# A transformer stack with several attention mixers and gated feed-forward blocks

A Trainium2 kernel in Tile, and a series of changes to it. Each change is traced through the code, then its result is given.

Weights stream from HBM through a ring of six `w` tiles; ScalarE copies each unit of up to 1024 columns into a `hi` part, VectorE writes the remainder into `lo`, and TensorE forms each product from three matmuls into PSUM tiles tagged `mm`. Each matmul row ends in `tick`, which advances every generator in `aux` by one step, prepares one more unit unless `last` or `quiet` is set and, by `rate` credits, advances the attention generator `heads` in `side`. `first` starts a layer before its norm factor is known: it multiplies unnormalised columns plus a bias column, then scales the product by `self.y`. In the mixers, `qk` normalises queries and keys into a shared `ar2` tile, and in `swa_mixer` and `fox_mixer` its `then` callback hands head pairs to `attend`. Tile gives slots to tiles at first write and orders each access after the earlier accesses in the code, so the order in which the generators issue their instructions decides what each read finds.

## The inputs

The reference program's inputs, by name, type and shape:

~~~text
x: float32 [1, 256, 1024]
c: float32 [1, 1024]
ada_w: float32 [1, 1024, 6144]
ada_b: float32 [1, 6144]
norm1_g: float32 [1, 1024]
w_in: float32 [1, 1024, 4096]
q_norm_g: float32 [1, 64]
k_norm_g: float32 [1, 64]
rel_bias: float32 [32, 8]
pool_w: float32 [1, 4, 128, 128]
pool_scale: float32 [1, 512]
w_branch_attn: float32 [1, 512, 1024]
w_branch_pool: float32 [1, 512, 1024]
w_out: float32 [1, 1024, 1024]
norm2_g: float32 [1, 1024]
w_up: float32 [1, 1024, 5632]
conv_w: float32 [1, 3, 5632]
conv_b: float32 [1, 5632]
w_down: float32 [1, 2816, 1024]
c_2: float32 [1, 1024]
ada_w_2: float32 [2, 1024, 9216]
ada_b_2: float32 [2, 9216]
norm_g_2: float32 [2, 3, 1024]
ffn_w13_2: float32 [2, 2, 1024, 5632]
ffn_w2_2: float32 [2, 2, 2816, 1024]
rel_bias_2: float32 [32, 16]
swa_w_in_2: float32 [1, 1024, 1536]
swa_w_out_2: float32 [1, 1024, 1024]
swa_q_g_2: float32 [1, 64]
swa_k_g_2: float32 [1, 64]
swa_sink_2: float32 [1, 16]
fox_w_in_2: float32 [1, 1024, 3088]
fox_w_out_2: float32 [1, 1024, 1024]
fox_b_f_2: float32 [1, 16]
fox_q_g_2: float32 [1, 64]
fox_k_g_2: float32 [1, 64]
~~~

## The kernel

This version passes the check below. Parts that the changes do not touch are left out, as marked.

~~~python
from collections import deque
from contextlib import ExitStack
import numpy as np
import concourse.bass as bass
from concourse import mybir
F32 = mybir.dt.float32
F32R = mybir.dt.float32r
AF = mybir.ActivationFunctionType
ALU = mybir.AluOpType
AX = mybir.AxisListType
P = 128
S = 256
D = 1024
KT = 8
DFF = 2816
FT = 22
EPS = 1e-6
NEG = -1e30
W1 = S + 2
RING = 6
UNITS = 5
POOL_WINDOWS = (2, 4, 8, 16)
_SM = [
# ... lines 24 to 27 left out
_CS = [("ident", 128), ("flip", 128), ("tri", 256), ("mask", 256), ("inv", 64)]
_OH = 766
def _cols(spec):
    at, out = 0, {}
    for n, w in spec:
        out[n] = (at, at + w)
        at += w
    return out, at
SMC, NSM = _cols(_SM)
CSC, NCS = _cols(_CS)
class K:
    def __init__(self, ctx, tc, a, out):
        self.tc, self.nc, self.a, self.out = tc, tc.nc, a, out
        ctx.enter_context(tc.manual_schedule())
        PS = bass.MemoryType.PSUM
        ep = lambda name, bufs=1, **k: ctx.enter_context(tc.tile_pool(name=name, bufs=bufs, **k))
# ... lines 44 to 70 left out
    def add_w(self, src, cols, cuts):
        self.items.append(dict(kind="w", src=src, cols=cols, cuts=cuts))
    def add_ada(self, pair, k, mode):
        self.items.append(dict(kind="ada", src=self.a["ada1" if pair < 3 else "ada2"][pair if pair < 3 else pair - 3, k],
                               cols=2048, pair=pair, k=k, mode=mode))
    def pump(self):
        while self.n_dma < len(self.items) and (self.n_dma < RING or self.items[self.n_dma - RING].get("done")):
            it = self.items[self.n_dma]
            if self.n_dma in self.hooks:
                self.hooks.pop(self.n_dma)()
            t = self.wr.tile([P, 2048], F32, name=f"w{self.n_dma}", tag="w")
            self.nc.sync.dma_start(t[:, : it["cols"]], it["src"])
            it["tile"] = t
            self.n_dma += 1
    def prep_one(self, force=False):
        if self.n_prep >= len(self.items):
            return False
        self.pump()
        it = self.items[self.n_prep]
        if "tile" not in it:
            return False
        if it["kind"] == "ada":
            if it["k"] == 0 and self.deferred and not force:
                return False
            self.ada(it)
            it["done"] = True
            self.n_prep += 1
            self.pump()
            return True
        if self.n_unit >= self.used + UNITS:
            return False
        j = it.setdefault("at", 0)
        lo_c, hi_c = it["cuts"][j], it["cuts"][j + 1]
        n = hi_c - lo_c
        hi = self.sp.tile([P, 1024], F32R, name=f"h{self.n_unit}", tag="uh")
        lo = self.sp.tile([P, 1024], F32R, name=f"l{self.n_unit}", tag="ul")
        src = it["tile"][:, lo_c:hi_c]
        self.nc.scalar.copy(hi[:, :n], src)
        self.lows.append((lo[:, :n], src, hi[:, :n], it if j + 2 == len(it["cuts"]) else {}))
        self.ready.append((hi, lo, n))
        self.n_unit += 1
        it["at"] = j + 1
        if j + 2 == len(it["cuts"]):
            self.n_prep += 1
        self.pump()
        return True
    def low_halves(self):
        todo, self.lows = self.lows, []
        for lo, src, hi, it in todo:
            self.nc.vector.tensor_tensor(lo, src, hi.bitcast(F32), op=ALU.subtract)
            it["done"] = True
    def prep(self, n=1):
        self.low_halves()
        while n and self.prep_one():
            self.low_halves()
            n -= 1
    def unit(self):
        while not self.ready:
            assert self.prep_one(True), "the stream stands still"
        if len(self.lows) >= len(self.ready):
            self.low_halves()
        return self.ready.popleft()
    def tick(self, last=False):
        self.aux_step()
        if not (last or self.quiet):
            self.low_halves()
            self.prep_one()
        self.credit = self.credit + self.rate if self.side else 0.0
        while self.credit >= 1:
            self.credit -= 1
            self.side_step()
    def side_step(self):
        while self.side:
            try:
                next(self.side[0])
                return True
            except StopIteration:
                self.side.popleft()
        return False
    def aux_step(self):
        for g in list(self.aux):
            if next(g, self) is self:
                self.aux.remove(g)
    def flush_side(self):
        while self.aux or self.side:
            self.aux_step()
            self.side_step()
    def soon(self, g):
        if next(g, self) is not self:
            self.aux.append(g)
    def run_deferred(self, now=False):
        todo, self.deferred = self.deferred, []
        for it in todo:
            it[0] -= 1
            if it[0] < 0 or now:
                it[1]()
            else:
                self.deferred.append(it)
    def sm(self, name, j=0, w=1):
        lo = SMC[name][0] + j
        return self.smt[:, lo : lo + w]
    def cs(self, name, lo=0, hi=None):
        b, e = CSC[name]
        return self.cst[:, b + lo : e if hi is None else b + hi]
    def ptile(self, tag, bufs=1, cols=512, name=None):
        return self.ps.tile([P, cols], F32, name=name or tag, tag=tag, bufs=bufs)
    def mm(self):
        t = self.ps.tile([P, 2, 512], F32, name="mm", tag="mm", bufs=2)
        return t[:, :, :S], [t[:, 0, :S], t[:, 1, :S]]
    def mm_wide(self):
        t = self.ps.tile([P, 2, 512], F32, name="mm", tag="mm", bufs=2)
        return t, [t[:, 0, :W1], t[:, 1, :W1]]
    def wtile(self, shape, tag, bufs, dt=F32):
        return self.wk.tile(shape, dt, name=tag, tag=tag, bufs=bufs)
    def split(self, hi, lo, src):
        self.nc.scalar.copy(hi, src)
        self.soon(self.low(hi, lo, src))
    def low(self, hi, lo, src):
        yield
        self.nc.vector.tensor_tensor(lo, src, hi.bitcast(F32), op=ALU.subtract)
# ... lines 191 to 228 left out
    def ada_done(self, p):
# ... lines 230 to 242 left out
        mod = self.cp.tile([P, 16], F32, name=f"mod{p}", tag=f"mod{p}")
        bias = self.sm("adab", p * 16, 16) if p < 3 else self.sm("adab2", (p - 3) * 16, 16)
        nc.vector.tensor_tensor(mod, tr.rearrange("p (b j) -> p b j", j=32)[:, :, 0], bias, op=ALU.add)
        for i in range(2):
# ... lines 247 to 259 left out
            if what == "a":
                g32 = self.cp.tile([P, 8], F32, name=f"g32{p}", tag=f"g32{p}{i}")
# ... lines 262 to 266 left out
    def square(self, n):
        nc = self.nc
        sq = self.wtile([P, S], "sq", 3)
        nc.scalar.activation(sq, self.x[n], AF.Square)
        if n == 0:
            self.nacc = self.wtile([P, S], "nacc", 1)
            self.sq0 = sq
        elif n == 1:
            nc.vector.tensor_tensor(self.nacc, self.sq0, sq, op=ALU.add)
        else:
            nc.vector.tensor_tensor(self.nacc, self.nacc, sq, op=ALU.add)
    def factor(self, n):
        nc = self.nc
        a = self.mods[self.key + ("a",)][:, n : n + 1]
        hh, hl = self.hs[n]
        nc.scalar.activation(hh[:, :S], self.x[n], AF.Identity, scale=a)
        nc.vector.scalar_tensor_tensor(hl[:, :S], self.x[n], a, hh[:, :S].bitcast(F32), op0=ALU.mult, op1=ALU.subtract)
    def fresh(self, key):
        nc = self.nc
        self.key = key
        hh = self.hp.tile([P, KT, W1], F32R, name="hh", tag="hh")
        hl = self.hp.tile([P, KT, W1], F32R, name="hl", tag="hl")
        self.hs = [(hh[:, n], hl[:, n]) for n in range(KT)]
        b = self.mods[key + ("b",)].unsqueeze(2).broadcast_to([P, KT, 2])
        nc.scalar.copy(hh[:, :, S:], b)
        nc.vector.tensor_tensor(hl[:, :, S:], b, hh[:, :, S:].bitcast(F32), op=ALU.subtract)
    def warm(self):
        self.nc.scalar.activation(self.junk, self.ones[:, :1], AF.Abs_reciprocal_sqrt)
    def rstd(self):
        nc = self.nc
        eps = 1024 * EPS
        ss = self.ptile("S", 2)[:, :S]
        nc.tensor.matmul(ss, self.ones, self.nacc, start=True, stop=True)
        y = self.wtile([P, S], "ny", 1)
        nc.scalar.activation(y, ss, AF.Abs_reciprocal_sqrt, bias=self.eps)
        t = self.wtile([P, S], "nu", 1)
        nc.vector.scalar_tensor_tensor(t, y, -0.5, y, op0=ALU.mult, op1=ALU.mult)
        nc.vector.scalar_tensor_tensor(t, ss, eps, t, op0=ALU.add, op1=ALU.mult)
        nc.vector.scalar_tensor_tensor(y, t, 1.5, y, op0=ALU.add, op1=ALU.mult)
        return y
    def norm(self, y, lo=0, hi=KT):
        nc = self.nc
        a, b = self.mods[self.key + ("a",)], self.mods[self.key + ("b",)]
        ts = {}
        for n in range(lo, hi + 1):
            if n < hi:
                ts[n] = self.wtile([P, S], "nt", 3)
                nc.vector.scalar_tensor_tensor(ts[n], self.x[n], a[:, n : n + 1], y, op0=ALU.mult, op1=ALU.mult)
                nc.scalar.activation(self.hs[n][0][:, :S], ts[n], AF.Identity, bias=b[:, n : n + 1])
            if n > lo:
                m = n - 1
                nc.vector.scalar_tensor_tensor(self.hs[m][1][:, :S], ts[m], b[:, m : m + 1], self.hs[m][0][:, :S].bitcast(F32),
                                               op0=ALU.add, op1=ALU.subtract)
        self.h = [(u[:, :S], v[:, :S]) for u, v in self.hs]
    def first(self, i):
        self.run_deferred()
        wide, outs = self.mm_wide()
        if i == 0:
            self.prep(1)
        self.ws(outs, self.hs[:4], stop=False)
        hi, lo, n = self.unit()
        self.ws(outs, self.hs[4:6], start=False, stop=False, unit=(hi[:, :512], lo[:, :512], 512), used=0)
        if i == 0:
            self.y = self.rstd()
            self.prep(1)
        self.ws(outs, self.hs[6:], start=False, unit=(hi[:, 512:], lo[:, 512:], 512))
        if i == 1:
            self.norm(self.y)
            self.quiet = False
        z = self.wtile([P, 2, S], "qn", 2)
        bw = self.wtile([P, 2], "bw", 2)
        self.nc.vector.tensor_copy(bw, wide[:, :, S])
        self.nc.vector.tensor_tensor(z, wide[:, :, :S], self.y.unsqueeze(1).broadcast_to([P, 2, S]), op=ALU.mult)
        return z, bw
    def ws(self, outs, xs, start=True, stop=True, wide=256, unit=None, base=0, used=1):
        hi, lo, n = unit or self.unit()
        rows = n // wide
        assert rows == len(xs)
        for r in range(rows):
            xh, xl = xs[r]
            for j, o in enumerate(outs):
                c = r * wide + base + j * P
                a, z = start and r == 0, stop and r == rows - 1
                self.nc.tensor.matmul(o, hi[:, c : c + P], xh, start=a, stop=False)
                self.nc.tensor.matmul(o, hi[:, c : c + P], xl, start=False, stop=False)
                self.nc.tensor.matmul(o, lo[:, c : c + P], xh, start=False, stop=z)
            if r == rows - 1:
                self.used += used
            self.tick(stop and r == rows - 1)
    def xs(self, outs, xs, start=True, stop=True):
        hi, lo, n = self.unit()
        rows = n // 256
        for r in range(rows):
            xh, xl = xs[r]
            wh, wl = hi[:, r * 256 : r * 256 + 256], lo[:, r * 256 : r * 256 + 256]
            for j, o in enumerate(outs):
# ... lines 363 to 367 left out
            if r == rows - 1:
                self.used += 1
            self.tick(stop and r == rows - 1)
    def proj(self, how):
        self.run_deferred()
        both, outs = self.mm()
        how(outs, self.h[:4], stop=False)
        how(outs, self.h[4:], start=False)
        return both
    def ffn(self, gate, after, conv=False):
        nc = self.nc
        ar = [self.ar.tile([P, 8, 2, S], F32R, name=f"g{i}", tag=f"ar{i}") for i in range(3)]
        gh = lambda i: (ar[i // 8][:, i % 8, 0, :], ar[i // 8][:, i % 8, 1, :])
        for i in range(FT):
            if i < 2:
                self.soon((self.conv_act if conv else self.act)(i, gh(i), *self.first(i)))
            else:
                self.soon((self.conv_act if conv else self.act)(i, gh(i), self.proj(self.ws)))
        for j in range(4):
            _, outs = self.mm()
            us = [4, 4, 4, 4, 3, 3]
            at = 0
            for n, u in enumerate(us):
# ... lines 391 to 396 left out
                else:
# ... lines 398 to 400 left out
                    after(j)
    def act(self, i, dst, z, bw=None):
        nc = self.nc
        s = self.wtile([P, 384], "p", 6)[:, :S]
# ... lines 405 to 416 left out
        nc.vector.tensor_tensor(dst[1], s, dst[0].bitcast(F32), op=ALU.subtract)
    def conv_act(self, i, dst, z, bw=None):
        nc = self.nc
        if bw is not None:
            for j in range(2):
                nc.scalar.activation(z[:, j], z[:, j], AF.Identity, bias=bw[:, j : j + 1])
        ys = []
        for j in range(2):
            u = j * FT + i
            y = self.wtile([P, 384], "p", 6)[:, :S]
            nc.scalar.activation(y, z[:, j], AF.Identity, bias=self.sm("cb", u), scale=self.sm("cw", 3 * u + 2))
            ys.append(y)
        yield
        for j in range(2):
            w = self.sm("cw", 3 * (j * FT + i), 3)
            for d in (1, 2):
                nc.vector.scalar_tensor_tensor(ys[j][:, d:], z[:, j, : S - d], w[:, 2 - d : 3 - d], ys[j][:, d:],
                                               op0=ALU.mult, op1=ALU.add)
        yield
        yield
# ... lines 437 to 439 left out
        yield
        nc.vector.tensor_tensor(s, s, v, op=ALU.mult)
        yield
        nc.scalar.copy(dst[0], s)
        yield
        nc.vector.tensor_tensor(dst[1], s, dst[0].bitcast(F32), op=ALU.subtract)
    def resid(self, outs, j, gate):
        g = self.mods[gate]
        for i in range(2):
            n = 2 * j + i
            self.nc.vector.scalar_tensor_tensor(self.x[n], outs[i], g[:, n : n + 1], self.x[n], op0=ALU.mult, op1=ALU.add)
    def to_norm(self, key):
        def f(j):
            if j == 0:
                self.fresh(key)
            if j == 1:
                self.warm()
            for n in (2 * j, 2 * j + 1):
                self.square(n)
            for n in (2 * j, 2 * j + 1):
                self.factor(n)
        return f
    def to_out(self, j):
        for n in (2 * j, 2 * j + 1):
            self.nc.sync.dma_start(self.out[n * P : n * P + P, :], self.x[n])
    def qk(self, both, dst, gains, then=None, by="ident"):
        nc = self.nc
        sq = self.wtile([P, 2, 256], "qn", 2)
        nc.scalar.activation(sq, both, AF.Square)
        yield
        r = self.wtile([P, 8], "r8", 2)
        nc.vector.tensor_reduce(r, sq.rearrange("p t (h d) -> p (t h) d", d=64), axis=AX.X, op=ALU.add)
        nc.vector.tensor_scalar(r, r, 64 * EPS, None, op0=ALU.add)
        nc.gpsimd.tensor_tensor(r, r, self.mhalf, op=ALU.pow)
        yield
        yield
        yield
        qn = self.wtile([P, 2, 256], "qn", 2)
        for t in range(2):
            nc.vector.tensor_tensor(qn[:, t].rearrange("p (h d) -> p h d", d=64), both[:, t].rearrange("p (h d) -> p h d", d=64),
                                    r[:, 4 * t : 4 * t + 4].unsqueeze(2).broadcast_to([P, 4, 64]), op=ALU.mult)
        yield
        yield
        yield
        yield
        ps = self.ptile("T")
        for j in range(2):
            for t in range(2):
                nc.tensor.transpose(ps[:, j * 256 + t * P : j * 256 + t * P + P], qn[:, t, j * P : j * P + P], self.cs(by))
        for d, g in zip(dst, gains):
            nc.scalar.activation(d, ps.rearrange("p (j s) -> p j s", j=2), AF.Identity, scale=g)
        if then is not None:
            then()
    def attend(self, pairs):
        self.pairs.extend(pairs)
        if not self.side:
            self.side.append(self.heads())
    def heads(self):
        one = two = None
        while self.pairs or one or two:
            pr = self.pairs.popleft() if self.pairs else None
            if pr is not None:
                self.scores(pr)
            if one is not None:
                self.scale(one)
            if pr is not None or one is not None:
                yield
            if pr is not None:
                self.soften(pr)
            if two is not None:
                self.turn(two, 0)
            if pr is not None or two is not None:
                yield
            if two is not None:
                self.turn(two, 1)
                yield
                self.values(two)
                self.n_done += 1
                yield
            one, two = pr, one
    def need(self, n):
        while self.n_done < n:
            self.aux_step()
            self.side_step()
        while self.aux:
            self.aux_step()
    def scores(self, pr):
        nc = self.nc
        pr["s"] = []
        for i in range(2):
            ps = self.ptile("S", 2)
            nc.tensor.matmul(ps[:, 0:128], pr["qT"][:, 0:128], pr["kz"][i][:, 0:128], start=True, stop=True, skip_group_check=True)
            nc.tensor.matmul(ps[:, 128:384], pr["qT"][:, 128:256], pr["kz"][i], start=True, stop=True, skip_group_check=True)
            pr["s"].append(ps)
    def soften(self, pr):
        nc = self.nc
        st = self.wtile([P, 3, 2, 2], "st", 4)
        pr["st"], pr["p"] = st, []
        sink = pr.get("sink")
        for i in range(2):
            ps = pr["s"][i]
            p = self.wtile([P, 384], "p", 6)
            b0, b1 = pr["bias"][i](p)
            init = 3e38 if sink is None else self.nsink[:, sink[i] : sink[i] + 1]
            nc.vector.tensor_tensor_reduce(p[:, 0:128], ps[:, 0:128], b0, -1.0, init, ALU.add, ALU.min, st[:, 0, i, 0:1])
            nc.vector.tensor_tensor_reduce(p[:, 128:384], ps[:, 128:384], b1, -1.0, init, ALU.add, ALU.min, st[:, 0, i, 1:2])
# ... lines 546 to 553 left out
    def scale(self, pr):
        nc = self.nc
        st = pr["st"]
        if pr.get("sink") is not None:
            nc.vector.tensor_tensor(st[:, 1], st[:, 1], st[:, 2], op=ALU.add)
        nc.vector.reciprocal(st[:, 1], st[:, 1])
        for i, p in enumerate(pr["p"]):
            nc.vector.tensor_scalar(p[:, 0:128], p[:, 0:128], st[:, 1, i, 0:1], None, op0=ALU.mult)
            nc.vector.tensor_scalar(p[:, 128:384], p[:, 128:384], st[:, 1, i, 1:2], None, op0=ALU.mult)
    def turn(self, pr, i):
        nc = self.nc
        p = pr["p"][i]
        ps = self.ptile("T")
        for j in range(3):
            nc.tensor.transpose(ps[:, j * P : j * P + P], p[:, j * P : j * P + P], self.cs(pr["by"]))
        pt = self.wtile([P, 384], "pt", 2)
        nc.scalar.copy(pt, ps[:, :384])
        pr.setdefault("pt", []).append(pt)
    def values(self, pr):
        nc = self.nc
        o = self.ptile("O")
        for i in range(2):
            nc.tensor.matmul(o[64 * i : 64 * i + 64, 0:256], pr["v"][i][:, 0], pr["pt"][i][:, 0:256],
                             start=True, stop=False, skip_group_check=True)
        for i in range(2):
            nc.tensor.matmul(o[64 * i : 64 * i + 64, 128:256], pr["v"][i][:, 1], pr["pt"][i][:, 256:384],
                             start=False, stop=True, skip_group_check=True)
        self.split(*pr["dst"], o[:, :S])
    def toeplitz(self, rel, rows, oh, name):
        nc = self.nc
        h = rel.shape[-1]
        ps = self.ptile("T")
        nc.tensor.matmul(ps[:h, :383], rel[:33], oh[:33], start=True, stop=True)
        t = self.wtile([P, 384], "pt", 2)
        nc.vector.tensor_copy(t[:h, :383], ps[:h, :383])
        scr = self.dr.tile([h, 383], F32, name=name)
        nc.gpsimd.dma_start(scr, t[:h, :383])
        return scr
    def load_bias(self, dst, scr, h):
        s = scr[:]
        self.nc.gpsimd.dma_start(dst, bass.AP(tensor=s.tensor, offset=s.offset, ap=[[1, P], [383, h], [1, S]]))
    def setup(self):
        nc, a = self.nc, self.a
        cp = self.cp
        self.smt = cp.tile([P, NSM], F32, name="smt")
        nc.sync.dma_start(self.smt, a["small"])
        self.x = []
        xt = self.xp.tile([P, KT, S], F32, name="xt")
        nc.sync.dma_start(xt, a["x"])
        self.x = [xt[:, n, :] for n in range(KT)]
        self.cst = cp.tile([P, NCS], F32, name="cst")
        self.ones = cp.tile([P, P], F32, name="ones")
        nc.vector.memset(self.ones, 1.0)
        self.mhalf = cp.tile([P, 8], F32, name="mhalf")
        nc.vector.memset(self.mhalf, -0.5)
        self.eps = cp.tile([P, 1], F32, name="eps")
        nc.vector.memset(self.eps, 1024 * EPS)
        self.junk = cp.tile([P, 1], F32, name="junk")
        self.acc = cp.tile([P, 2048], F32, name="acc")
        self.modacc = cp.tile([P, 512], F32, name="modacc")
        self.cact = cp.tile([P, 16], F32, name="cact")
        nc.scalar.activation(self.cact, self.sm("c", 0, 16), AF.Silu)
        self.crep = []
        for i in range(2):
            t = cp.tile([P, 8, 32], F32, name=f"crep{i}")
            nc.vector.tensor_copy(t, self.cact[:, 8 * i : 8 * i + 8].unsqueeze(2).broadcast_to([P, 8, 32]))
            self.crep.append(t)
        self.nsink = cp.tile([P, 16], F32, name="nsink")
        nc.vector.tensor_scalar(self.nsink, self.sm("sink", 0, 16), -1.0, None, op0=ALU.mult)
        self.kg = {}
        for n in ("kg", "skg", "fkg"):
            t = cp.tile([P, 2], F32, name=f"{n}2")
# ... lines 626 to 630 left out
    def load_consts(self):
        nc = self.nc
        nc.sync.dma_start(self.cst, self.a["consts"])
        self.oh = self.ar.tile([P, _OH], F32, name="oh", tag="ar0")
        nc.sync.dma_start(self.oh[:33], self.a["onehot"])
    def biases(self):
        self.scr1 = self.toeplitz(self.sm("rb", 0, 8), 33, self.oh[:, 0:383], "scr1")
        self.scr2 = self.toeplitz(self.sm("rb2", 0, 16), 33, self.oh[:, 383:766], "scr2")
    def block1_mixer(self, key, gate, after):
        nc = self.nc
        ar1 = self.ar.tile([P, 16, S], F32R, name="b1b", tag="ar1")
        at = [(ar1[:, 2 * i], ar1[:, 2 * i + 1]) for i in range(4)]
        pl = [(ar1[:, 8 + 2 * i], ar1[:, 9 + 2 * i]) for i in range(4)]
        ar2 = self.ar.tile([P, 16, S], F32, name="b1c", tag="ar2")
        for g in range(2):
# ... lines 646 to 650 left out
            if g == 0:
                self.biases()
                ar0 = self.ar.tile([P, 16, S], F32, name="b1a", tag="ar0")
# ... lines 654 to 681 left out
        mt = self.ar.tile([P, 2, 8, S], F32R, name="b1m", tag="ar2")
        m = [(mt[:, 0, i], mt[:, 1, i]) for i in range(8)]
        for ch in range(2):
            for src, gt in ((at, sga), (pl, sgp)):
                for np_ in range(2):
                    self.run_deferred()
                    both, outs = self.mm()
                    self.ws(outs, src)
                    n = slice(ch * 4 + np_ * 2, ch * 4 + np_ * 2 + 2)
                    nc.vector.tensor_tensor(gt[:, n], both, gt[:, n], op=ALU.mult)
                    if gt is sgp:
                        nc.vector.tensor_tensor(sga[:, n], sga[:, n], sgp[:, n], op=ALU.add)
                        self.split(mt[:, 0, n], mt[:, 1, n], sga[:, n])
        self.mix_out(m, gate, after, 0)
    def pool(self, outs, i, ext, pl):
        nc = self.nc
        for j in range(2):
            g = 2 * i + j
            w = POOL_WINDOWS[g]
            pt = self.wtile([P, S], "nt", 3)
            nc.scalar.copy(pt, outs[:, j])
            nc.scalar.copy(ext[0][:, 16:], outs[:, j])
            cur, d = 0, 1
            while d < w:
                nc.vector.tensor_tensor(ext[1 - cur][:, 16:], ext[cur][:, 16:], ext[cur][:, 16 - d : 16 - d + S], op=ALU.add)
                cur, d = 1 - cur, 2 * d
            e = ext[cur]
            z = self.wtile([P, S], "ny", 1)
            nc.vector.scalar_tensor_tensor(z, e[:, 16:], 1.0 / w, pt, op0=ALU.mult, op1=ALU.subtract)
            f = self.wtile([P, 16], "f16", 2)
            nc.vector.tensor_tensor(f, e[:, 16:32], self.cs("inv", 16 * g, 16 * g + 16), op=ALU.mult)
            nc.vector.tensor_tensor(z[:, :16], f, pt[:, :16], op=ALU.subtract)
            yield
            yield
            yield
            ps = self.ptile("T")
            nc.tensor.matmul(ps[:, :S], self.sm("poolw", 128 * g, 128), z, start=True, stop=True)
            t = self.wtile([P, S], "nu", 1)
            nc.scalar.activation(t, ps[:, :S], AF.Identity, scale=self.sm("psc", g))
            self.split(*pl[g], t)
            yield
    def tokens(self, v):
        self.nc.scalar.copy(v, self.proj(self.xs))
    def turned(self, i, then):
        nc = self.nc
        z, bw = self.first(i)
        def rest():
            for j in range(2):
                nc.scalar.activation(z[:, j], z[:, j], AF.Identity, bias=bw[:, j : j + 1])
            yield
            yield
            ps = self.ptile("T").rearrange("p (t c) -> p t c", t=2)
            for j in range(2):
                for t in range(2):
                    nc.tensor.transpose(ps[:, t, j * P : j * P + P], z[:, j, t * P : t * P + P], self.cs("ident"))
            yield from then(ps)
        self.soon(rest())
    def keep(self, v):
        def f(ps):
            self.nc.scalar.copy(v, ps)
            yield
        return f
    def mix_out(self, at, gate, after, late=8):
        self.rate = 1.0
        outs = {}
        for j in (2, 3, 0, 1):
            self.run_deferred()
            outs[j] = self.mm()[1]
            self.need(min(late, 3))
            self.ws(outs[j], at[0:3], stop=False)
            self.need(min(late, 6))
            self.ws(outs[j], at[3:6], start=False, stop=j > 1)
            if j > 1:
                self.resid(outs[j], j, gate)
        self.flush_side()
        for j in range(4):
            if j % 2 == 0:
                hi, lo, n = self.unit()
            if j > 1:
                outs[j] = self.mm()[1]
            c = slice(512 * (j % 2), 512 * (j % 2) + 512)
            self.quiet = j == 3
            self.ws(outs[j], at[6:], start=j > 1, unit=(hi[:, c], lo[:, c], 512), used=j % 2)
            self.resid(outs[j], j, gate)
            after(j)
    def swa_mixer(self, gate, after):
        bt = self.ar.tile([P, 16, S], F32, name="swab", tag="ar0")
        self.load_bias(bt, self.scr2, 16)
        ar1 = self.ar.tile([P, 16, S], F32R, name="swaa", tag="ar1")
        at = [(ar1[:, 2 * i], ar1[:, 2 * i + 1]) for i in range(8)]
        ar2 = self.ar.tile([P, 16, S], F32, name="swac", tag="ar2")
        kz = [ar2[:, 2 * s : 2 * s + 2] for s in range(2)]
        v = ar2[:, 4:6]
        self.rate, self.n_done = 1.15, 0
        self.turned(0, lambda ps: self.qk(ps, kz, [self.kg["skg"][:, s : s + 1] for s in range(2)]))
        for i in range(4):
            qT = ar2[:, 6 + 2 * (i % 3) : 8 + 2 * (i % 3)]
            pairs = []
            for j in range(2):
                hs = [8 * (i // 2) + 4 * s + 2 * (i % 2) + j for s in range(2)]
                kv = [2 * (i // 2) + s for s in range(2)]
                pairs.append(dict(
                    qT=qT[:, j], kz=[kz[s][:, i // 2] for s in range(2)],
                    v=[v[:, :, u * 64 : u * 64 + 64] for u in kv],
                    bias=[lambda p, h=h: (bt[:, h, 128:256], bt[:, h, 0:256]) for h in hs],
                    sink=hs, dst=at[2 * i + j], by="flip"))
            norm = lambda ps, qT=qT, pairs=pairs: self.qk(ps, [qT], [self.sm("sqg")], by="flip", then=lambda: self.attend(pairs))
            if i == 0:
                self.turned(1, norm)
                self.tokens(v)
            else:
                self.soon(norm(self.proj(self.xs)))
        self.mix_out(at, gate, after)
    def fox_gates(self, o, fb, fq):
        nc = self.nc
        x = self.wtile([P, S], "ny", 1)[:16]
        nc.scalar.activation(x, o[:16], AF.Identity, bias=self.sm("fb")[:16])
        e = self.wtile([P, S], "nu", 1)[:16]
        nc.vector.scalar_tensor_tensor(e, x, -1.0, x, op0=ALU.mult, op1=ALU.max)
        nc.scalar.activation(e, e, AF.Exp, scale=-1.0)
        nc.scalar.activation(e, e, AF.Ln, bias=self.ones[:16, :1])
        yield
        nc.vector.scalar_tensor_tensor(x, x, 0.0, e, op0=ALU.min, op1=ALU.subtract)
        yield
        ps = self.ptile("T")
        for t in range(2):
            nc.tensor.transpose(ps[:, 16 * t : 16 * t + 16], x[:, t * P : t * P + P], self.cs("ident", 0, 16)[:16])
        lf = self.wtile([P, 2, 16], "lf", 1)
        nc.vector.tensor_copy(lf, ps[:, :32].rearrange("p (t h) -> p t h", t=2))
        yield
        tri = self.cs("tri")
        ps = self.ptile("T")
        nc.tensor.matmul(ps[:16, :S], lf[:, 0], tri, start=True, stop=False, skip_group_check=True)
        nc.tensor.matmul(ps[:16, P:S], lf[:, 1], tri[:, :P], start=False, stop=True, skip_group_check=True)
        nf = self.wtile([P, S], "nt", 3)[:16]
        nc.vector.tensor_scalar(nf, ps[:16, :S], -1.0, None, op0=ALU.mult)
        scr = self.dr.tile([16, S], F32, name="scrf")
        nc.gpsimd.dma_start(scr, nf)
        s = scr[:]
        nc.gpsimd.dma_start(fb, bass.AP(tensor=s.tensor, offset=s.offset, ap=[[0, P], [S, 16], [1, S]]))
        yield
        ps = self.ptile("T")
        nc.tensor.matmul(ps[:, 0:16], tri[:, :P], lf[:, 0], start=True, stop=True, skip_group_check=True)
        nc.tensor.matmul(ps[:, 16:32], self.ones, lf[:, 0], start=True, stop=False, skip_group_check=True)
        nc.tensor.matmul(ps[:, 16:32], tri[:, :P], lf[:, 1], start=False, stop=True, skip_group_check=True)
        nc.vector.tensor_copy(fq, ps[:, :32].rearrange("p (t h) -> p t h", t=2))
    def fox_bias(self, d, h, fb, fq):
        nc = self.nc
        mask = self.cs("mask")
        nc.vector.scalar_tensor_tensor(d[:, 0:128], fb[:, h, 0:128], fq[:, 0, h : h + 1], mask[:, 128:256], op0=ALU.add, op1=ALU.add)
        nc.vector.scalar_tensor_tensor(d[:, 128:384], fb[:, h], fq[:, 1, h : h + 1], mask, op0=ALU.add, op1=ALU.add)
        return d[:, 0:128], d[:, 128:384]
    def fox_mixer(self, gate, after):
        fb = self.ar.tile([P, 16, S], F32, name="foxb", tag="ar0")
        ar1 = self.ar.tile([P, 16, S], F32R, name="foxa", tag="ar1")
        at = [(ar1[:, 2 * i], ar1[:, 2 * i + 1]) for i in range(8)]
        ar2 = self.ar.tile([P, 16, S], F32, name="foxc", tag="ar2")
        fq = self.wtile([P, 2, 16], "fq", 1)
        self.rate, self.n_done = 0.5, 0
        for g in range(4):
            b = 8 * (g % 2)
            qT, v = ar2[:, b : b + 2], ar2[:, b + 6 : b + 8]
            kz = [ar2[:, b + 2 + 2 * s : b + 4 + 2 * s] for s in range(2)]
            pairs = []
            for j in range(2):
                hs = [4 * g + 2 * j + s for s in range(2)]
                pairs.append(dict(
                    qT=qT[:, j], kz=[kz[s][:, j] for s in range(2)],
                    v=[v[:, :, (2 * j + s) * 64 : (2 * j + s) * 64 + 64] for s in range(2)],
                    bias=[lambda p, h=h: self.fox_bias(p, h, fb, fq) for h in hs],
                    dst=at[2 * g + j], by="ident"))
            norms = [lambda ps, qT=qT: self.qk(ps, [qT], [self.sm("fqg")]),
                     lambda ps, kz=kz, pairs=pairs: self.qk(ps, kz, [self.kg["fkg"][:, s : s + 1] for s in range(2)],
                                                            then=lambda: self.attend(pairs))]
            if g == 0:
                for i in range(2):
                    self.turned(i, norms[i])
                self.run_deferred()
                o = self.mm()[1][0]
                self.ws([o], self.h, wide=P)
                self.soon(self.fox_gates(o, fb, fq))
            else:
                for f in norms:
                    self.soon(f(self.proj(self.xs)))
            self.tokens(v)
        self.mix_out(at, gate, after)
FULL = [0, 1024, 2048]
def stream(k, a):
    def up(t):
        return [(t[i], 2048, FULL) for i in range(FT)]
    def down(t):
        return [(t[j, :, lo * 256 : hi * 256], (hi - lo) * 256, [0, (hi - lo) * 128, (hi - lo) * 256])
                for j in range(4) for lo, hi in ((0, 8), (8, 16), (16, 22))]
    def whole(t, n):
        return [(t[i], 2048, FULL) for i in range(n)]
    def out(t):
        return [(t[:, c : c + 1536], 1536, [0, 768, 1536]) for c in range(0, 6144, 1536)] + [(t[:, 6144:], 2048, FULL)]
    br = [(a[n][c], 2048, FULL) for c in range(2) for n in ("wba", "wbp")]
    fox = whole(a["fox_in"], 12)
    phases = [
        (whole(a["w_in"], 16) + br + out(a["w_out"]), [(16, 6, 22, "ve")]),
        (up(a["w_up"]) + down(a["w_down"]), [(8, 3, 19, "pe"), (9, 24, 33, "ve")]),
        (up(a["w13"][0]) + down(a["w2"][0]), [(8, 4, 20, "ve"), (9, 22, 32, "ve")]),
        (whole(a["swa_in"], 6) + out(a["swa_out"]), [(6, 3, 9, "pe")]),
        (up(a["w13"][1]) + down(a["w2"][1]), [(8, 4, 20, "ve"), (9, 22, 32, "ve")]),
        (up(a["w13"][2]) + down(a["w2"][2]), [(6, 4, 20, "ve"), (9, 22, 32, "ve")]),
        (fox[:2] + [(a["fox_f"], 1024, [0, 1024])] + fox[2:] + out(a["fox_out"]), []),
        (up(a["w13"][3]) + down(a["w2"][3]), []),
    ]
    todo = deque((p, q) for p in range(1, 12) for q in range(8))
    for q in range(8):
        k.add_ada(0, q, "pe")
    for ws, parts in phases:
        at = {}
        for n, lo, hi, mode in parts:
            for r in range(n):
                at.setdefault(lo + int(r * (hi - lo) / n), []).append(mode)
        for c, w in enumerate(ws):
            for mode in at.get(c, []):
                k.add_ada(*todo.popleft(), mode)
# ... lines 902 to 904 left out
    for i, it in enumerate(its):
        if it["kind"] == "ada":
            nx = its[i + 1] if i + 1 < len(its) else {}
            it["last"] = not (nx.get("kind") == "ada" and nx["mode"] == it["mode"] and nx["pair"] == it["pair"])
def body(tc, a, out, stop=99):
    with ExitStack() as ctx:
# ... lines 911 to 925 left out
        k.norm(y)
        nxt = lambda i, key: k.to_out if stop == i else k.to_norm(key)
        k.block1_mixer(N1, N1 + ("g",), nxt(0, N2))
        if stop == 0:
            return
        k.ffn(N2 + ("g",), nxt(1, (0, 0)), conv=True)
        if stop == 1:
            return
# ... lines 934 to 949 left out
def _bucket(dist):
    n = np.maximum(dist, 0)
    nf = np.maximum(n, 1).astype(np.float32)
    large = 16 + (np.log(nf / np.float32(16)) / np.float32(np.log(8.0)) * np.float32(16)).astype(np.int32)
    return np.where(n < 16, n, np.minimum(large, 31))
def _lay(i):
    f = lambda n: np.asarray(i[n])
    vec = lambda v: v.reshape(-1, P).T
    rep = lambda v: np.tile(v.reshape(-1), 2).reshape(P, 1)
    def cols(w):
        r, n = w.shape
        return np.ascontiguousarray(w.reshape(r // P, P, n // 256, 256).transpose(2, 1, 0, 3)).reshape(n // 256, P, r * 2)
    def out(w):
        a = w.reshape(8, P, 4, 256)
        c = lambda j, lo, hi: a[lo:hi, :, j].transpose(1, 0, 2).reshape(P, -1)
        return np.concatenate([c(j, 0, 6) for j in (2, 3, 0, 1)] + [c(j, 6, 8) for j in range(4)], axis=1)
    def up(w):
        return np.ascontiguousarray(w.reshape(8, P, 2, FT, P).transpose(3, 1, 0, 2, 4)).reshape(FT, P, 2048)
    def branch(w):
        return np.ascontiguousarray(w.reshape(4, P, 2, 2, 256).transpose(2, 1, 3, 0, 4)).reshape(2, P, 2048)
    def ada(w):
        v = w.shape[1] // D
        return w.reshape(8, P, v // 2, 2, 8, 4, 32).transpose(2, 0, 1, 5, 3, 4, 6)
# ... lines 973 to 999 left out
    def put(n, v):
        lo, hi = SMC[n]
        sm[: v.shape[0], lo:hi] = v
# ... lines 1003 to 1036 left out
def kernel(**inputs):
    import concourse.bacc as _bacc
    import concourse.tile as _tile
    from concourse.bass_utils import run_bass_kernel_spmd as _run
    nc = _bacc.Bacc("TRN2", target_bir_lowering=False, num_devices=1)
    lay = _lay(inputs)
    a = {n: nc.dram_tensor(f"in_{n}", v.shape, F32, kind="ExternalInput").ap() for n, v in lay.items()}
    out = nc.dram_tensor("out_0_dram", (D, S), F32, kind="ExternalOutput").ap()
    with _tile.TileContext(nc) as tc:
        body(tc, a, out)
    r = _run(nc, [{f"in_{n}": v for n, v in lay.items()}], core_ids=[0])
    return np.ascontiguousarray(r.results[0]["out_0_dram"].T).reshape(1, S, D)
~~~

## The check

Each version is built for the chip and then run in the instruction-level simulator with its race detector on. The run must end, and the outputs must be finite and agree with the reference within bounds. A version can fail by a data race (a PSUM bank conflict among them), a semaphore race, a deadlock, NaN or inf, wrong values, a read of memory that it has not written, or a refusal by the build. The simulator fills memory that was never written with NaN and refuses most reads of bytes that still belong to an earlier tile. Tile gives a tile its slot at its first write; tiles of one tag take their slots in the order in which the code first writes them, while other ready work may be reordered; a deadlock over slots is found when the kernel is built.

## Change 1, to the kernel above

~~~diff
--- before.py
+++ after.py
@@ -318,25 +318,33 @@
                 nc.vector.scalar_tensor_tensor(self.hs[m][1][:, :S], ts[m], b[:, m : m + 1], self.hs[m][0][:, :S].bitcast(F32),
                                                op0=ALU.add, op1=ALU.subtract)
         self.h = [(u[:, :S], v[:, :S]) for u, v in self.hs]
-    def first(self, i):
+    def first(self, i, flags=False):
         self.run_deferred()
         wide, outs = self.mm_wide()
         if i == 0:
             self.prep(1)
-        self.ws(outs, self.hs[:4], stop=False)
-        hi, lo, n = self.unit()
-        self.ws(outs, self.hs[4:6], start=False, stop=False, unit=(hi[:, :512], lo[:, :512], 512), used=0)
+        if flags:
+            hi, lo, n = self.unit()
+            w, outs, m = P, outs[:1], 1
+            a, b = (hi[:, :768], lo[:, :768], 768), (hi[:, 768:], lo[:, 768:], 256)
+            self.ws(outs, self.hs[:6], stop=False, unit=a, used=0, wide=P)
+        else:
+            self.ws(outs, self.hs[:4], stop=False)
+            hi, lo, n = self.unit()
+            w, m = 2 * P, 2
+            a, b = (hi[:, :512], lo[:, :512], 512), (hi[:, 512:], lo[:, 512:], 512)
+            self.ws(outs, self.hs[4:6], start=False, stop=False, unit=a, used=0)
         if i == 0:
             self.y = self.rstd()
             self.prep(1)
-        self.ws(outs, self.hs[6:], start=False, unit=(hi[:, 512:], lo[:, 512:], 512))
+        self.ws(outs, self.hs[6:], start=False, unit=b, wide=w)
         if i == 1:
             self.norm(self.y)
             self.quiet = False
         z = self.wtile([P, 2, S], "qn", 2)
         bw = self.wtile([P, 2], "bw", 2)
-        self.nc.vector.tensor_copy(bw, wide[:, :, S])
-        self.nc.vector.tensor_tensor(z, wide[:, :, :S], self.y.unsqueeze(1).broadcast_to([P, 2, S]), op=ALU.mult)
+        self.nc.vector.tensor_copy(bw[:, :m], wide[:, :m, S])
+        self.nc.vector.tensor_tensor(z[:, :m], wide[:, :m, :S], self.y.unsqueeze(1).broadcast_to([P, m, S]), op=ALU.mult)
         return z, bw
     def ws(self, outs, xs, start=True, stop=True, wide=256, unit=None, base=0, used=1):
         hi, lo, n = unit or self.unit()
@@ -464,11 +472,13 @@
             self.nc.sync.dma_start(self.out[n * P : n * P + P, :], self.x[n])
     def qk(self, both, dst, gains, then=None, by="ident"):
         nc = self.nc
-        sq = self.wtile([P, 2, 256], "qn", 2)
-        nc.scalar.activation(sq, both, AF.Square)
+        sq = [self.wtile([P, S], "sq", 3) for t in range(2)]
+        for t in range(2):
+            nc.scalar.activation(sq[t], both[:, t], AF.Square)
         yield
         r = self.wtile([P, 8], "r8", 2)
-        nc.vector.tensor_reduce(r, sq.rearrange("p t (h d) -> p (t h) d", d=64), axis=AX.X, op=ALU.add)
+        for t in range(2):
+            nc.vector.tensor_reduce(r[:, 4 * t : 4 * t + 4], sq[t].rearrange("p (h d) -> p h d", d=64), axis=AX.X, op=ALU.add)
         nc.vector.tensor_scalar(r, r, 64 * EPS, None, op0=ALU.add)
         nc.gpsimd.tensor_tensor(r, r, self.mhalf, op=ALU.pow)
         yield
@@ -729,7 +739,10 @@
             for j in range(2):
                 nc.scalar.activation(z[:, j], z[:, j], AF.Identity, bias=bw[:, j : j + 1])
             yield
-            yield
+            while self.quiet:
+                yield
+            for _ in range(12 * i):
+                yield
             ps = self.ptile("T").rearrange("p (t c) -> p t c", t=2)
             for j in range(2):
                 for t in range(2):
@@ -792,10 +805,13 @@
             else:
                 self.soon(norm(self.proj(self.xs)))
         self.mix_out(at, gate, after)
-    def fox_gates(self, o, fb, fq):
-        nc = self.nc
-        x = self.wtile([P, S], "ny", 1)[:16]
-        nc.scalar.activation(x, o[:16], AF.Identity, bias=self.sm("fb")[:16])
+    def fox_gates(self, z, bw, fb, fq):
+        nc = self.nc
+        x = z[:16, 0]
+        nc.vector.tensor_tensor(bw[:16, :1], bw[:16, :1], self.sm("fb")[:16], op=ALU.add)
+        nc.scalar.activation(x, x, AF.Identity, bias=bw[:16, :1])
+        while self.quiet:
+            yield
         e = self.wtile([P, S], "nu", 1)[:16]
         nc.vector.scalar_tensor_tensor(e, x, -1.0, x, op0=ALU.mult, op1=ALU.max)
         nc.scalar.activation(e, e, AF.Exp, scale=-1.0)
@@ -854,12 +870,9 @@
                      lambda ps, kz=kz, pairs=pairs: self.qk(ps, kz, [self.kg["fkg"][:, s : s + 1] for s in range(2)],
                                                             then=lambda: self.attend(pairs))]
             if g == 0:
-                for i in range(2):
-                    self.turned(i, norms[i])
-                self.run_deferred()
-                o = self.mm()[1][0]
-                self.ws([o], self.h, wide=P)
-                self.soon(self.fox_gates(o, fb, fq))
+                self.soon(self.fox_gates(*self.first(0, True), fb, fq))
+                self.turned(1, norms[0])
+                self.soon(norms[1](self.proj(self.xs)))
             else:
                 for f in norms:
                     self.soon(f(self.proj(self.xs)))
@@ -885,7 +898,7 @@
         (whole(a["swa_in"], 6) + out(a["swa_out"]), [(6, 3, 9, "pe")]),
         (up(a["w13"][1]) + down(a["w2"][1]), [(8, 4, 20, "ve"), (9, 22, 32, "ve")]),
         (up(a["w13"][2]) + down(a["w2"][2]), [(6, 4, 20, "ve"), (9, 22, 32, "ve")]),
-        (fox[:2] + [(a["fox_f"], 1024, [0, 1024])] + fox[2:] + out(a["fox_out"]), []),
+        ([(a["fox_f"], 1024, [0, 1024])] + fox + out(a["fox_out"]), []),
         (up(a["w13"][3]) + down(a["w2"][3]), []),
     ]
     todo = deque((p, q) for p in range(1, 12) for q in range(8))
~~~

The change opens the fox block with the gate projection through `first(0, True)`, moves `fox_f` to the front of its phase, delays `turned`'s transposes and puts `qk`'s squares under the `sq` tag. Two things are to be checked: whether group 0's `qT` is written before `attend(pairs)` lets `scores` read it, and whether every `qn` slot is released before its next tile's first write.

`turned(1, norms[0])` writes group 0's `qT`; `norms[1]`, whose `then` is `self.attend(pairs)`, writes `kz`. `first(1)` has set `self.quiet = False`, so `rest` spends 12 steps in `for _ in range(12 * i)`. Step 13 issues its transposes and `qk`'s squares, and eight yields later, at step 21, `qT` is written. The `proj` for `kz` makes 8 ticks, one step each. Its own `qk` then starts, and its eight yields end on tick 8 of `self.tokens(v)`, which is step 16. There `kz` makes the first write into the `foxc` tile and `attend` fills `side`.

With `rate` 0.5 the credit reaches 1 on the next tick, step 17, and `scores` reads `pr["qT"][:, 0:128]`, four steps before its write. `ar2[:, 0:2]` still holds bytes of the feed-forward's `g2`, which shares tag `ar2`, so the read is refused.

The `qn` slots hold. The gates' `z` is last read by step 3, before `kz`'s `qn` at step 12; `turned`'s `z` is last read at step 13, before `qT`'s `qn` at step 17.

Verdict: it reads memory that it has not written, or goes out of bounds.

Result: the version read memory that it had not written, or went out of bounds.

~~~text
RuntimeError: Attempt to read data for sbuf tensor foxc_12567 (id: 1431) accessed memory that's potentially conflicting with
  - g2_10334 (line 387, 
~~~

## Change 2, to the kernel above

~~~diff
--- before.py
+++ after.py
@@ -318,25 +318,33 @@
                 nc.vector.scalar_tensor_tensor(self.hs[m][1][:, :S], ts[m], b[:, m : m + 1], self.hs[m][0][:, :S].bitcast(F32),
                                                op0=ALU.add, op1=ALU.subtract)
         self.h = [(u[:, :S], v[:, :S]) for u, v in self.hs]
-    def first(self, i):
+    def first(self, i, flags=False):
         self.run_deferred()
         wide, outs = self.mm_wide()
         if i == 0:
             self.prep(1)
-        self.ws(outs, self.hs[:4], stop=False)
-        hi, lo, n = self.unit()
-        self.ws(outs, self.hs[4:6], start=False, stop=False, unit=(hi[:, :512], lo[:, :512], 512), used=0)
+        if flags:
+            hi, lo, n = self.unit()
+            w, outs, m = P, outs[:1], 1
+            a, b = (hi[:, :768], lo[:, :768], 768), (hi[:, 768:], lo[:, 768:], 256)
+            self.ws(outs, self.hs[:6], stop=False, unit=a, used=0, wide=P)
+        else:
+            self.ws(outs, self.hs[:4], stop=False)
+            hi, lo, n = self.unit()
+            w, m = 2 * P, 2
+            a, b = (hi[:, :512], lo[:, :512], 512), (hi[:, 512:], lo[:, 512:], 512)
+            self.ws(outs, self.hs[4:6], start=False, stop=False, unit=a, used=0)
         if i == 0:
             self.y = self.rstd()
             self.prep(1)
-        self.ws(outs, self.hs[6:], start=False, unit=(hi[:, 512:], lo[:, 512:], 512))
+        self.ws(outs, self.hs[6:], start=False, unit=b, wide=w)
         if i == 1:
             self.norm(self.y)
             self.quiet = False
         z = self.wtile([P, 2, S], "qn", 2)
         bw = self.wtile([P, 2], "bw", 2)
-        self.nc.vector.tensor_copy(bw, wide[:, :, S])
-        self.nc.vector.tensor_tensor(z, wide[:, :, :S], self.y.unsqueeze(1).broadcast_to([P, 2, S]), op=ALU.mult)
+        self.nc.vector.tensor_copy(bw[:, :m], wide[:, :m, S])
+        self.nc.vector.tensor_tensor(z[:, :m], wide[:, :m, :S], self.y.unsqueeze(1).broadcast_to([P, m, S]), op=ALU.mult)
         return z, bw
     def ws(self, outs, xs, start=True, stop=True, wide=256, unit=None, base=0, used=1):
         hi, lo, n = unit or self.unit()
@@ -464,11 +472,13 @@
             self.nc.sync.dma_start(self.out[n * P : n * P + P, :], self.x[n])
     def qk(self, both, dst, gains, then=None, by="ident"):
         nc = self.nc
-        sq = self.wtile([P, 2, 256], "qn", 2)
-        nc.scalar.activation(sq, both, AF.Square)
+        sq = [self.wtile([P, S], "sq", 3) for t in range(2)]
+        for t in range(2):
+            nc.scalar.activation(sq[t], both[:, t], AF.Square)
         yield
         r = self.wtile([P, 8], "r8", 2)
-        nc.vector.tensor_reduce(r, sq.rearrange("p t (h d) -> p (t h) d", d=64), axis=AX.X, op=ALU.add)
+        for t in range(2):
+            nc.vector.tensor_reduce(r[:, 4 * t : 4 * t + 4], sq[t].rearrange("p (h d) -> p h d", d=64), axis=AX.X, op=ALU.add)
         nc.vector.tensor_scalar(r, r, 64 * EPS, None, op0=ALU.add)
         nc.gpsimd.tensor_tensor(r, r, self.mhalf, op=ALU.pow)
         yield
@@ -729,7 +739,10 @@
             for j in range(2):
                 nc.scalar.activation(z[:, j], z[:, j], AF.Identity, bias=bw[:, j : j + 1])
             yield
-            yield
+            while self.quiet:
+                yield
+            for _ in range(12 * i):
+                yield
             ps = self.ptile("T").rearrange("p (t c) -> p t c", t=2)
             for j in range(2):
                 for t in range(2):
@@ -792,10 +805,13 @@
             else:
                 self.soon(norm(self.proj(self.xs)))
         self.mix_out(at, gate, after)
-    def fox_gates(self, o, fb, fq):
-        nc = self.nc
-        x = self.wtile([P, S], "ny", 1)[:16]
-        nc.scalar.activation(x, o[:16], AF.Identity, bias=self.sm("fb")[:16])
+    def fox_gates(self, z, bw, fb, fq):
+        nc = self.nc
+        x = z[:16, 0]
+        nc.vector.tensor_tensor(bw[:16, :1], bw[:16, :1], self.sm("fb")[:16], op=ALU.add)
+        nc.scalar.activation(x, x, AF.Identity, bias=bw[:16, :1])
+        while self.quiet:
+            yield
         e = self.wtile([P, S], "nu", 1)[:16]
         nc.vector.scalar_tensor_tensor(e, x, -1.0, x, op0=ALU.mult, op1=ALU.max)
         nc.scalar.activation(e, e, AF.Exp, scale=-1.0)
@@ -854,12 +870,9 @@
                      lambda ps, kz=kz, pairs=pairs: self.qk(ps, kz, [self.kg["fkg"][:, s : s + 1] for s in range(2)],
                                                             then=lambda: self.attend(pairs))]
             if g == 0:
-                for i in range(2):
-                    self.turned(i, norms[i])
-                self.run_deferred()
-                o = self.mm()[1][0]
-                self.ws([o], self.h, wide=P)
-                self.soon(self.fox_gates(o, fb, fq))
+                self.soon(self.fox_gates(*self.first(0, True), fb, fq))
+                self.turned(1, norms[0])
+                self.soon(norms[1](self.proj(self.xs)))
             else:
                 for f in norms:
                     self.soon(f(self.proj(self.xs)))
~~~

The change opens the fox block with the gate projection through `first(0, True)`, delays `turned`'s transposes and puts `qk`'s squares under the `sq` tag, leaving the list in `stream` as it is. Two things are to be checked: whether group 0's `qT` is written before `scores` reads it, and whether each `unit()` call in `fox_mixer` receives the weights its matmuls expect.

`attend(pairs)` hangs on `norms[1]` alone, which writes `kz`, while `qT` comes from `turned(1, norms[0])`. Counting ticks after `turned` returns, `rest` waits out 12 steps, issues its transposes and squares at 13, and writes `qT` eight yields later, at 21. The `kz` projection uses ticks 1 to 8; its `qk` needs eight more and finishes at 16, inside `tokens`. `attend` then starts `heads`, the credit goes 0.5, 1.0, and `scores` reads `qT` at tick 17. The `foxc` tile got its slot when `kz` was written, but its `qT` rows still belong to `g2` of the same tag `ar2`. The read is refused.

The stream holds a second fault. It still delivers `fox[:2]` before `fox_f`, each `fox` item as two units. `first(0, True)` takes half of `fox[0]`, `first(1)` takes the next two halves, and the `kz` projection gets the last half of `fox[1]` and `fox_f`. Each of these units has 1024 columns, so `assert rows == len(xs)` passes. Those wrong values would show in the final comparison, and the refused read ends the run before it.

Verdict: it reads memory that it has not written, or goes out of bounds.

Result: the version read memory that it had not written, or went out of bounds.

~~~text
RuntimeError: Attempt to read data for sbuf tensor foxc_12565 (id: 1430) accessed memory that's potentially conflicting with
  - g2_10334 (line 387, 
~~~

## Change 3, to the kernel above

~~~diff
--- before.py
+++ after.py
@@ -318,18 +318,26 @@
                 nc.vector.scalar_tensor_tensor(self.hs[m][1][:, :S], ts[m], b[:, m : m + 1], self.hs[m][0][:, :S].bitcast(F32),
                                                op0=ALU.add, op1=ALU.subtract)
         self.h = [(u[:, :S], v[:, :S]) for u, v in self.hs]
-    def first(self, i):
+    def first(self, i, flags=False):
         self.run_deferred()
         wide, outs = self.mm_wide()
         if i == 0:
             self.prep(1)
-        self.ws(outs, self.hs[:4], stop=False)
-        hi, lo, n = self.unit()
-        self.ws(outs, self.hs[4:6], start=False, stop=False, unit=(hi[:, :512], lo[:, :512], 512), used=0)
+        if flags:
+            hi, lo, n = self.unit()
+            w, outs, m = P, outs[:1], 1
+            a, b = (hi[:, :768], lo[:, :768], 768), (hi[:, 768:], lo[:, 768:], 256)
+            self.ws(outs, self.hs[:6], stop=False, unit=a, used=0, wide=P)
+        else:
+            self.ws(outs, self.hs[:4], stop=False)
+            hi, lo, n = self.unit()
+            w, m = 2 * P, 2
+            a, b = (hi[:, :512], lo[:, :512], 512), (hi[:, 512:], lo[:, 512:], 512)
+            self.ws(outs, self.hs[4:6], start=False, stop=False, unit=a, used=0)
         if i == 0:
             self.y = self.rstd()
             self.prep(1)
-        self.ws(outs, self.hs[6:], start=False, unit=(hi[:, 512:], lo[:, 512:], 512))
+        self.ws(outs, self.hs[6:], start=False, unit=b, wide=w)
         if i == 1:
             self.norm(self.y)
             self.quiet = False
@@ -464,11 +472,13 @@
             self.nc.sync.dma_start(self.out[n * P : n * P + P, :], self.x[n])
     def qk(self, both, dst, gains, then=None, by="ident"):
         nc = self.nc
-        sq = self.wtile([P, 2, 256], "qn", 2)
-        nc.scalar.activation(sq, both, AF.Square)
+        sq = [self.wtile([P, S], "sq", 3) for t in range(2)]
+        for t in range(2):
+            nc.scalar.activation(sq[t], both[:, t], AF.Square)
         yield
         r = self.wtile([P, 8], "r8", 2)
-        nc.vector.tensor_reduce(r, sq.rearrange("p t (h d) -> p (t h) d", d=64), axis=AX.X, op=ALU.add)
+        for t in range(2):
+            nc.vector.tensor_reduce(r[:, 4 * t : 4 * t + 4], sq[t].rearrange("p (h d) -> p h d", d=64), axis=AX.X, op=ALU.add)
         nc.vector.tensor_scalar(r, r, 64 * EPS, None, op0=ALU.add)
         nc.gpsimd.tensor_tensor(r, r, self.mhalf, op=ALU.pow)
         yield
@@ -494,6 +504,9 @@
         self.pairs.extend(pairs)
         if not self.side:
             self.side.append(self.heads())
+    def both(self, pairs):
+        left = [None]
+        return lambda: left.pop() if left else self.attend(pairs)
     def heads(self):
         one = two = None
         while self.pairs or one or two:
@@ -729,7 +742,10 @@
             for j in range(2):
                 nc.scalar.activation(z[:, j], z[:, j], AF.Identity, bias=bw[:, j : j + 1])
             yield
-            yield
+            while self.quiet:
+                yield
+            for _ in range(12 * i):
+                yield
             ps = self.ptile("T").rearrange("p (t c) -> p t c", t=2)
             for j in range(2):
                 for t in range(2):
@@ -792,10 +808,13 @@
             else:
                 self.soon(norm(self.proj(self.xs)))
         self.mix_out(at, gate, after)
-    def fox_gates(self, o, fb, fq):
-        nc = self.nc
-        x = self.wtile([P, S], "ny", 1)[:16]
-        nc.scalar.activation(x, o[:16], AF.Identity, bias=self.sm("fb")[:16])
+    def fox_gates(self, z, bw, fb, fq):
+        nc = self.nc
+        x = z[:16, 0]
+        nc.vector.tensor_tensor(bw[:16, :1], bw[:16, :1], self.sm("fb")[:16], op=ALU.add)
+        nc.scalar.activation(x, x, AF.Identity, bias=bw[:16, :1])
+        while self.quiet:
+            yield
         e = self.wtile([P, S], "nu", 1)[:16]
         nc.vector.scalar_tensor_tensor(e, x, -1.0, x, op0=ALU.mult, op1=ALU.max)
         nc.scalar.activation(e, e, AF.Exp, scale=-1.0)
@@ -850,16 +869,13 @@
                     v=[v[:, :, (2 * j + s) * 64 : (2 * j + s) * 64 + 64] for s in range(2)],
                     bias=[lambda p, h=h: self.fox_bias(p, h, fb, fq) for h in hs],
                     dst=at[2 * g + j], by="ident"))
-            norms = [lambda ps, qT=qT: self.qk(ps, [qT], [self.sm("fqg")]),
-                     lambda ps, kz=kz, pairs=pairs: self.qk(ps, kz, [self.kg["fkg"][:, s : s + 1] for s in range(2)],
-                                                            then=lambda: self.attend(pairs))]
+            then = self.both(pairs)
+            norms = [lambda ps, qT=qT, then=then: self.qk(ps, [qT], [self.sm("fqg")], then=then),
+                     lambda ps, kz=kz, then=then: self.qk(ps, kz, [self.kg["fkg"][:, s : s + 1] for s in range(2)], then=then)]
             if g == 0:
-                for i in range(2):
-                    self.turned(i, norms[i])
-                self.run_deferred()
-                o = self.mm()[1][0]
-                self.ws([o], self.h, wide=P)
-                self.soon(self.fox_gates(o, fb, fq))
+                self.soon(self.fox_gates(*self.first(0, True), fb, fq))
+                self.turned(1, norms[0])
+                self.soon(norms[1](self.proj(self.xs)))
             else:
                 for f in norms:
                     self.soon(f(self.proj(self.xs)))
@@ -885,7 +901,7 @@
         (whole(a["swa_in"], 6) + out(a["swa_out"]), [(6, 3, 9, "pe")]),
         (up(a["w13"][1]) + down(a["w2"][1]), [(8, 4, 20, "ve"), (9, 22, 32, "ve")]),
         (up(a["w13"][2]) + down(a["w2"][2]), [(6, 4, 20, "ve"), (9, 22, 32, "ve")]),
-        (fox[:2] + [(a["fox_f"], 1024, [0, 1024])] + fox[2:] + out(a["fox_out"]), []),
+        ([(a["fox_f"], 1024, [0, 1024])] + fox + out(a["fox_out"]), []),
         (up(a["w13"][3]) + down(a["w2"][3]), []),
     ]
     todo = deque((p, q) for p in range(1, 12) for q in range(8))
~~~

The change opens the fox block with the gate projection through `first(0, True)`, moves `fox_f` first, puts `qk`'s squares under `sq` and lets `both` call `attend` at a group's second norm. Two things are to be checked: whether everything `first` reads from `wide` with `flags` set may be read, and whether `qT` and `kz` are both written before `scores` reads them.

With `flags` set, `outs[:1]` leaves one target, `t[:, 0, :W1]`, so all eight rows of matmuls write columns 0 to 257 of plane 0. The tile is `[P, 2, 512]` in fp32, which makes each plane 2 KiB, one bank, and the Trainium skill's PSUM page says a matmul targets one bank. The lines below are unchanged: `self.nc.vector.tensor_copy(bw, wide[:, :, S])` reads column 256 of both planes.

Plane 1 has no writer in this tile. Tag `mm` has two slots that earlier layers used, so that column still belongs to an earlier `mm` tile and the copy is refused. The `tensor_tensor` into `z` repeats the fault one instruction later. Only the simulator's rule is broken: `fox_gates` reads just `z[:16, 0]` and `bw[:16, :1]`, so on a chip the stale halves reach nobody.

The order of `qT` and `kz` holds. Both norms share one `then`; the first call pops `left`, the second runs `attend`, and each call follows its `qk`'s write into `dst`.

Verdict: it reads memory that it has not written, or goes out of bounds.

Result: the version read memory that it had not written, or went out of bounds.

~~~text
RuntimeError: Attempt to read data for psum tensor mm_12569 (id: 255) accessed memory that's potentially conflicting with
  - mm_10335 (line 181, 
~~~

## Change 4, to the kernel above

~~~diff
--- before.py
+++ after.py
@@ -318,18 +318,26 @@
                 nc.vector.scalar_tensor_tensor(self.hs[m][1][:, :S], ts[m], b[:, m : m + 1], self.hs[m][0][:, :S].bitcast(F32),
                                                op0=ALU.add, op1=ALU.subtract)
         self.h = [(u[:, :S], v[:, :S]) for u, v in self.hs]
-    def first(self, i):
+    def first(self, i, flags=False):
         self.run_deferred()
         wide, outs = self.mm_wide()
         if i == 0:
             self.prep(1)
-        self.ws(outs, self.hs[:4], stop=False)
-        hi, lo, n = self.unit()
-        self.ws(outs, self.hs[4:6], start=False, stop=False, unit=(hi[:, :512], lo[:, :512], 512), used=0)
+        if flags:
+            hi, lo, n = self.unit()
+            w, outs, m = P, outs[:1], 1
+            a, b = (hi[:, :768], lo[:, :768], 768), (hi[:, 768:], lo[:, 768:], 256)
+            self.ws(outs, self.hs[:6], stop=False, unit=a, used=0, wide=P)
+        else:
+            self.ws(outs, self.hs[:4], stop=False)
+            hi, lo, n = self.unit()
+            w, m = 2 * P, 2
+            a, b = (hi[:, :512], lo[:, :512], 512), (hi[:, 512:], lo[:, 512:], 512)
+            self.ws(outs, self.hs[4:6], start=False, stop=False, unit=a, used=0)
         if i == 0:
             self.y = self.rstd()
             self.prep(1)
-        self.ws(outs, self.hs[6:], start=False, unit=(hi[:, 512:], lo[:, 512:], 512))
+        self.ws(outs, self.hs[6:], start=False, unit=b, wide=w)
         if i == 1:
             self.norm(self.y)
             self.quiet = False
@@ -494,6 +502,9 @@
         self.pairs.extend(pairs)
         if not self.side:
             self.side.append(self.heads())
+    def both(self, pairs):
+        left = [None]
+        return lambda: left.pop() if left else self.attend(pairs)
     def heads(self):
         one = two = None
         while self.pairs or one or two:
@@ -729,7 +740,10 @@
             for j in range(2):
                 nc.scalar.activation(z[:, j], z[:, j], AF.Identity, bias=bw[:, j : j + 1])
             yield
-            yield
+            while self.quiet:
+                yield
+            for _ in range(12 * i):
+                yield
             ps = self.ptile("T").rearrange("p (t c) -> p t c", t=2)
             for j in range(2):
                 for t in range(2):
@@ -792,10 +806,13 @@
             else:
                 self.soon(norm(self.proj(self.xs)))
         self.mix_out(at, gate, after)
-    def fox_gates(self, o, fb, fq):
-        nc = self.nc
-        x = self.wtile([P, S], "ny", 1)[:16]
-        nc.scalar.activation(x, o[:16], AF.Identity, bias=self.sm("fb")[:16])
+    def fox_gates(self, z, bw, fb, fq):
+        nc = self.nc
+        x = z[:16, 0]
+        nc.vector.tensor_tensor(bw[:16, :1], bw[:16, :1], self.sm("fb")[:16], op=ALU.add)
+        nc.scalar.activation(x, x, AF.Identity, bias=bw[:16, :1])
+        while self.quiet:
+            yield
         e = self.wtile([P, S], "nu", 1)[:16]
         nc.vector.scalar_tensor_tensor(e, x, -1.0, x, op0=ALU.mult, op1=ALU.max)
         nc.scalar.activation(e, e, AF.Exp, scale=-1.0)
@@ -850,16 +867,13 @@
                     v=[v[:, :, (2 * j + s) * 64 : (2 * j + s) * 64 + 64] for s in range(2)],
                     bias=[lambda p, h=h: self.fox_bias(p, h, fb, fq) for h in hs],
                     dst=at[2 * g + j], by="ident"))
-            norms = [lambda ps, qT=qT: self.qk(ps, [qT], [self.sm("fqg")]),
-                     lambda ps, kz=kz, pairs=pairs: self.qk(ps, kz, [self.kg["fkg"][:, s : s + 1] for s in range(2)],
-                                                            then=lambda: self.attend(pairs))]
+            then = self.both(pairs)
+            norms = [lambda ps, qT=qT, then=then: self.qk(ps, [qT], [self.sm("fqg")], then=then),
+                     lambda ps, kz=kz, then=then: self.qk(ps, kz, [self.kg["fkg"][:, s : s + 1] for s in range(2)], then=then)]
             if g == 0:
-                for i in range(2):
-                    self.turned(i, norms[i])
-                self.run_deferred()
-                o = self.mm()[1][0]
-                self.ws([o], self.h, wide=P)
-                self.soon(self.fox_gates(o, fb, fq))
+                self.soon(self.fox_gates(*self.first(0, True), fb, fq))
+                self.turned(1, norms[0])
+                self.soon(norms[1](self.proj(self.xs)))
             else:
                 for f in norms:
                     self.soon(f(self.proj(self.xs)))
@@ -885,7 +899,7 @@
         (whole(a["swa_in"], 6) + out(a["swa_out"]), [(6, 3, 9, "pe")]),
         (up(a["w13"][1]) + down(a["w2"][1]), [(8, 4, 20, "ve"), (9, 22, 32, "ve")]),
         (up(a["w13"][2]) + down(a["w2"][2]), [(6, 4, 20, "ve"), (9, 22, 32, "ve")]),
-        (fox[:2] + [(a["fox_f"], 1024, [0, 1024])] + fox[2:] + out(a["fox_out"]), []),
+        ([(a["fox_f"], 1024, [0, 1024])] + fox + out(a["fox_out"]), []),
         (up(a["w13"][3]) + down(a["w2"][3]), []),
     ]
     todo = deque((p, q) for p in range(1, 12) for q in range(8))
~~~

The change opens the fox block with the gate projection through `first(0, True)`, moves `fox_f` first, delays `turned`'s transposes and lets `both` call `attend` at a group's second norm. Two things are to be checked: whether the two `qn` slots serve every `z`, `sq` and `qn` tile without a circular wait, and whether everything `first` reads from `wide` with `flags` set may be read.

Count ticks after `turned` returns. The gates' `z` and `turned`'s `z` hold the two `qn` slots. `fox_gates` issues its last read of `z` by tick 3, so `kz`'s `sq`, written after tick 8, finds a slot. That `sq` is reduced at tick 9, before `kz`'s `qn` at 12. `turned`'s transposes come at 13, ahead of `qT`'s `sq` in the same step. That `sq` is reduced at 14 and `kz`'s `qn` transposed at 16, before `qT`'s `qn` at 17. Each first write finds a tile whose readers were all issued earlier, so no circle closes.

With `flags`, `outs[:1]` sends every matmul to `t[:, 0, :W1]`. Plane 1 of the `[P, 2, 512]` tile, a separate 2 KiB bank, is never written. Yet `tensor_copy(bw, wide[:, :, S])` reads column 256 of both planes, and plane 1 still holds bytes of an earlier tile from the two `mm` slots. The copy is refused, before the read into `z`, which also takes both planes. A chip would not be harmed: `fox_gates` uses only `z[:16, 0]` and `bw[:16, :1]`.

Verdict: it reads memory that it has not written, or goes out of bounds.

Result: the version read memory that it had not written, or went out of bounds.

~~~text
RuntimeError: Attempt to read data for psum tensor mm_12542 (id: 255) accessed memory that's potentially conflicting with
  - mm_10308 (line 181, 
~~~
